# One Hymba layer: mLSTM, sparse attention, sliding-window attention and output projection

A Trainium2 kernel in Tile, and a series of changes to it. Each change is traced through the code, then its result is given.

The kernel loads `x` in 128-token by 512-column tiles, transposes them on PE into `hTh` and a remainder `hTl`, and forms each projection as three float32r products that stand in for one float32 product. `g0_all` runs the first weight group over eight trips of two `k` blocks, while later groups stream through the `raw`, `wh` and `wl` tiles of `ws`. Python generators, stepped as lanes, emit the mLSTM, compressed, selected and sliding-window attention work between those matmuls. Most intermediates take one of the 46 "u" slots, and PSUM is shared by four `wk` buffers and four `acc` buffers of one bank each. The framework derives the semaphores from the reads and writes of each tile, and a tile holds its slot from its first write to its last use.

## The inputs

The reference program's inputs, by name, type and shape:

~~~text
x: float32 [1, 512, 2048]
norm_g: float32 [1, 2048]
w_in: float32 [1, 2048, 8224]
w_out: float32 [1, 2048, 2048]
cmp_pe_k: float32 [1, 32, 64]
cmp_w1_k: float32 [1, 2048, 64]
cmp_w2_k: float32 [1, 64, 64]
cmp_pe_v: float32 [1, 32, 64]
cmp_w1_v: float32 [1, 2048, 64]
cmp_w2_v: float32 [1, 64, 64]
mlstm_conv_w: float32 [1, 4, 2048]
mlstm_conv_b: float32 [1, 2048]
mlstm_i_bias: float32 [1, 4]
mlstm_f_bias: float32 [1, 4]
mlstm_norm_g: float32 [1, 1024]
swa_sinks: float32 [1, 8]
final_norm_g: float32 [2048]
~~~

## The kernel

This version passes the check below. Parts that the changes do not touch are left out, as marked.

~~~python
from contextlib import ExitStack
import numpy as np
import concourse.bass as bass
import concourse.tile as tile
from concourse import mybir
from concourse._compat import with_exitstack
import concourse._compat as _compat
def _warn_once_fixed(msg, *args, **kwargs):
    kwargs.pop("level", None)
    pass
_compat.warn_once_per_call_stack = _warn_once_fixed
_compat.log.warn_once_per_call_stack = _warn_once_fixed
try:
    import concourse.bass as _b
    _b.log.warn_once_per_call_stack = _warn_once_fixed
except Exception:
    pass
F32 = mybir.dt.float32
F32R = mybir.dt.float32r
AF = mybir.ActivationFunctionType
OP = mybir.AluOpType
AX = mybir.AxisListType
T, D, P = 512, 2048, 128
NU = 46
PA, PC, PT, PH, PB_, PQ, PN, PE_ = 4, 4, 4, 4, 6, 4, 2, 2
KT = D // P
NT = T // P
EPS = 1e-6
NEG = -1.0e30
C_ID, C_DM, C_CM, C_CP, C_CS, C_VA, C_TR, C_SL, C_N = 0, 128, 640, 896, 1024, 1152, 1156, 1668, 2180
def make_consts():
    c = np.zeros((P, C_N), np.float32)
    p = np.arange(P)[:, None]
    c[:, C_ID:C_DM] = np.eye(P)
    dist = 384 + p - np.arange(512)[None]
    c[:, C_DM:C_CM] = np.where(dist >= 0, -dist, NEG)
    dist = 128 + p - np.arange(256)[None]
    c[:, C_CM:C_CP] = np.where((dist >= 0) & (dist < 128), -dist, NEG)
    t = (np.arange(NT)[None] * P + p)
    i = np.arange(32)
    vis = (i[None, None] * 16 + 31 <= t[:, :, None]) & (i < 31)
    c[:, C_CP:C_CS] = np.where(vis, 0.0, NEG).reshape(P, 128)
    c[:, C_CS:C_VA] = np.where(p <= np.arange(P)[None], 0.0, NEG)
    c[:, C_VA:C_TR] = vis.any(-1)
    c[:, C_TR:C_SL] = p <= np.arange(512)[None]
    for h in range(4):
        c[h, C_SL + h * P:C_SL + (h + 1) * P] = 1.0
    return c
@with_exitstack
def hymba_layer(ctx, tc, x, norm_g, w_in, w_out, pe_k, w1_k, w2_k, pe_v, w1_v, w2_v, conv_w, conv_b,
                i_bias, f_bias, mnorm_g, sinks, final_g, consts, out):
    nc = tc.nc
    PE, ACT, DVE, POOL, SP = nc.tensor, nc.scalar, nc.vector, nc.gpsimd, nc.sync
    cp = ctx.enter_context(tc.tile_pool(name="cp", bufs=1))
    big = ctx.enter_context(tc.tile_pool(name="big", bufs=8))
    ws = ctx.enter_context(tc.tile_pool(name="ws", bufs=3))
    ar = ctx.enter_context(tc.tile_pool(name="ar", bufs=NU))
    sm = ctx.enter_context(tc.tile_pool(name="sm", bufs=4))
    ps = ctx.enter_context(tc.tile_pool(name="ps", bufs=4, space=bass.MemoryType.PSUM))
    ctx.enter_context(tc.manual_schedule())
    def U(name, dt=F32):
        return ar.tile([P, 516], dt, tag="u", name=name)
    rot = {"acc": 0, "wk": 0}
    def WK(name):
        return ps.tile([P, 512], F32, tag="wk", bufs=4, name=name)
    def ACC(name):
        rot["acc"] = (rot["acc"] + 1) % 4
        return ps.tile([P, 512], F32, tag=f"acc{rot['acc']}", bufs=1, name=name)
    def S(name, n, bufs=4):
        return sm.tile([P, n], F32, tag=name, bufs=bufs, name=name)
    def f(ap):
        return ap.bitcast(F32)
    epst = cp.tile([P, 1], F32, name="epst")
    DVE.memset(epst, EPS)
    def rsqrt(y, q, n_mean, tag):
        n = q.shape[-1]
        s = S(tag + "s", n, 2)
        v = S(tag + "v", n, 2)
        t = S(tag + "t", n, 2)
        ACT.activation(s, q, AF.Sqrt, scale=1.0 / n_mean, bias=epst)
        DVE.tensor_scalar(v, q, 1.0 / n_mean, EPS, op0=OP.mult, op1=OP.add)
        DVE.reciprocal(y, s)
        if n == 1:
            DVE.scalar_tensor_tensor(t, v, y, y, op0=OP.mult, op1=OP.mult)
        else:
            DVE.tensor_mul(t, v, y)
            DVE.tensor_mul(t, t, y)
        DVE.tensor_scalar(t, t, -0.5, 1.5, op0=OP.mult, op1=OP.add)
        DVE.tensor_mul(y, y, t)
    def hilo(src, hi, lo, hi_eng=None):
        if hi_eng is DVE:
            DVE.tensor_copy(hi, src)
        else:
            ACT.copy(hi, src)
        DVE.tensor_tensor(lo, src, f(hi), op=OP.subtract)
    def hilo2(src, hi, lo):
        ACT.copy(hi, src)
        later(lambda: DVE.tensor_tensor(lo, src, f(hi), op=OP.subtract))
    RAW, WH, WL = {}, {}, {}
    class Group:
        def __init__(self, name, w, segs, mode, evac, kps=2):
            self.name, self.w, self.segs, self.mode, self.evac, self.kps = name, w, segs, mode, evac, kps
            self.n = sum(b - a for a, b in segs)
    def dma_piece(g, i, eng=None):
        kps = g.kps
        raw = ws.tile([P, kps, g.n], F32, tag="raw", bufs=3, name="raw")
        o = 0
        for a, b in g.segs:
            src = g.w[i * kps * P:(i + 1) * kps * P, a:b]
            SP.dma_start(raw[:, :, o:o + b - a], src.rearrange("(k p) c -> p k c", p=P))
            o += b - a
        RAW[g.name, i] = raw
    def split_piece(g, i):
# ... lines 114 to 116 left out
        for j in range(0, g.kps, per):
            t = {}
            def hi_(j=j, t=t):
# ... lines 120 to 122 left out
                else:
                    t["h"] = ws.tile([P, per, g.n], F32R, tag="wh", bufs=6, name="wh")
                    t["l"] = ws.tile([P, per, g.n], F32R, tag="wl", bufs=6, name="wl")
# ... lines 126 to 131 left out
            def lo_(j=j, t=t):
                for q in range(per):
                    k = i * g.kps + j + q
                    if g.mode == "O":
                        DVE.tensor_tensor(t["l"][:, q], raw[:, j + q], f(t["h"][:, q]), op=OP.subtract)
                    else:
                        DVE.scalar_tensor_tensor(t["l"][:, q], raw[:, j + q], gcol[:, k:k + 1], f(t["h"][:, q]),
                                                 op0=OP.mult, op1=OP.subtract)
                    WH[g.name, k] = t["h"][:, q]
                    WL[g.name, k] = t["l"][:, q]
# ... lines 142 to 146 left out
    def later(fn, n=1):
        tasks.append((clock[0] + n, fn))
    def step():
        clock[0] += 1
        for tk in [tk for tk in tasks if tk[0] <= clock[0]]:
            tasks.remove(tk)
            tk[1]()
        for l in list(lanes):
            try:
                next(l)
            except StopIteration:
                lanes.remove(l)
    def pause(n):
        for _ in range(n):
            yield
    def start(gen):
        lanes.append(gen)
        return gen
    def finish(*gens):
        while any(g in lanes for g in gens):
            step()
    ident = cp.tile([P, P], F32, name="ident")
    gcol = cp.tile([P, KT], F32, name="gcol")
    ngrow = U("ngrow")
    ACT.dma_start(ident, consts[:, C_ID:C_DM])
    POOL.dma_start(ngrow[:KT, :P], norm_g[0].rearrange("(k p) -> k p", p=P))
    idle = cp.tile([P, 512], mybir.dt.bfloat16, name="idle")
    DVE.memset(idle, 0.0)
    def spin(n):
        p = WK("spin")
        for _ in range(n):
            PE.matmul(p, idle[:, :P], idle, start=True, stop=True)
    g0 = Group("g0", w_in[0], [(896, 1024), (1152, 1304), (7584, 7712), (4888, 4896)], "T", None)
    X = {}
    def load_x(t, c, a=0, b=4):
        if a == 0:
            X.setdefault(t, {})[c] = U(f"x{t}_{c}")
        SP.dma_start(X[t][c][:, a * P:b * P], x[0, t * P:(t + 1) * P, c * 512 + a * P:c * 512 + b * P])
    hTh = [big.tile([P, 4, T], F32R, tag="b4", name=f"hTh{c}") for c in range(4)]
    hTl = [big.tile([P, 4, T], F32R, tag="b4", name=f"hTl{c}") for c in range(4)]
    def HH(k, a=0, b=T):
        return hTh[k // 4][:, k % 4, a:b]
    def HL(k, a=0, b=T):
        return hTl[k // 4][:, k % 4, a:b]
    B = {}
    G0H, G0L, G0R = {}, {}, {}
    def g0_dma(i, engs=(SP, SP, SP)):
        raw = ws.tile([P, 2, 416], F32, tag="raw", bufs=3, name="raw")
        for j in ((0, 1), (1, 2)) if i == 0 else ((0, 2),):
            o = 0
            for eng, (a, b) in zip((*engs, POOL), g0.segs):
                src = w_in[0, (2 * i + j[0]) * P:(2 * i + j[1]) * P, a:b].rearrange("(k p) c -> p k c", p=P)
                eng.dma_start(raw[:, j[0]:j[1], o:o + b - a], src)
                o += b - a
        G0R[i] = raw
    def g0_split(i):
        raw = G0R.pop(i)
        for j in range(2):
            k = 2 * i + j
            hi, lo = U("g0h", F32R), U("g0l", F32R)
            ACT.activation(hi[:, :416], raw[:, j], AF.Copy, scale=gcol[:, k:k + 1])
            DVE.scalar_tensor_tensor(lo[:, :416], raw[:, j], gcol[:, k:k + 1], f(hi[:, :416]),
                                     op0=OP.mult, op1=OP.subtract)
            G0H[k], G0L[k] = hi, lo
    rcol, rhalf = cp.tile([P, NT], F32, name="rcol"), cp.tile([P, NT], F32, name="rhalf")
    xssq = cp.tile([P, 4 * NT], F32, name="xssq")
    def x_square(t, c):
        junk = U("junk")
        ACT.activation(junk[:, :512], X[t].pop(c)[:, :512], AF.Square, accum_out=xssq[:, 4 * t + c:4 * t + c + 1])
    def x_rms():
        v = S("xq", NT, 2)
        DVE.tensor_reduce(v, xssq.rearrange("p (t c) -> p t c", c=4), axis=AX.X, op=OP.add)
        rsqrt(rcol, v, D, "x")
        DVE.tensor_scalar(rhalf, rcol, 0.5, None, op0=OP.mult)
    def x_transpose(t, c, a=0, b=4):
        p = WK("xT")
        for q in range(a, b):
            PE.transpose(p[:, q * P:(q + 1) * P], X[t][c][:, q * P:(q + 1) * P], ident)
        pv = p.rearrange("p (b t) -> p b t", b=4)[:, a:b]
        hi = hTh[c][:, a:b, t * P:(t + 1) * P]
        ACT.copy(hi, pv)
        DVE.tensor_tensor(hTl[c][:, a:b, t * P:(t + 1) * P], pv, f(hi), op=OP.subtract)
    load_x(0, 0, 0, 2)
    g0_dma(0, (ACT, SP, ACT))
    warm = S("warm", 1)
    ACT.activation(warm, epst, AF.Sqrt)
    for t in (1, 2, 3):
        load_x(t, 0, 0, 2)
    g0_dma(1, (SP, SP, ACT))
    for t in range(NT):
        load_x(t, 0, 2, 4)
    g0_dma(2)
    for t in range(NT):
        load_x(t, 1)
    spin(8)
    p = WK("gT")
    PE.transpose(p[:, :KT], ngrow[:KT, :P], ident[:KT, :KT])
    ACT.copy(gcol, p[:, :KT])
    VG = {}
    accs = {}
    def g0_mm(t, k):
        if k == 0:
            accs[t] = ACC("acc")
        acc, s = accs[t], (t * P, (t + 1) * P)
        PE.matmul(acc[:, :416], HH(k, *s), G0H[k][:, :416], start=(k == 0), stop=False)
        PE.matmul(acc[:, :416], HL(k, *s), G0H[k][:, :416], start=False, stop=False)
        PE.matmul(acc[:, :416], HH(k, *s), G0L[k][:, :416], start=False, stop=(k == KT - 1))
    def g0_evac(t):
        VG[t] = U(f"vg{t}")
        ACT.activation(VG[t][:, :416], accs[t][:, :416], AF.Copy, scale=rcol[:, t:t + 1])
    def g0_all(dma_next, split_next):
        need = {4 * h + t: (t, 0, 2 * h, 2 * h + 2) for h in range(2) for t in range(NT)}
        need.update({8 * c + t: (t, c) for c in range(1, 4) for t in range(NT)})
        x_transpose(*need[0])
        spin(3)
        g0_split(0)
        x_transpose(*need[1])
        g0_dma(3)
        for h in range(8):
            c, j = h // 2, h % 2
            if h in (1, 3):
                for t in range(NT):
                    load_x(t, (h + 3) // 2)
            if h == 4:
                load_params()
            if h == 7:
                x_rms()
            for t in range(NT):
                if 4 * h + t + 2 in need:
                    x_transpose(*need[4 * h + t + 2])
                if h < 7 and t == 1:
                    g0_split(h + 1)
                    if h + 4 < 8:
                        g0_dma(h + 4)
                    else:
                        dma_next()
                if h == 7 and t in (0, 1):
                    split_next(t)
                if j == (0 if c == 3 else 1):
                    x_square(t, c)
                g0_mm(t, 2 * h)
                g0_mm(t, 2 * h + 1)
                if t == 3:
                    for k in (2 * h, 2 * h + 1):
                        del G0H[k], G0L[k]
                if h == 7:
                    g0_evac(t)
        start(r_rows())
    def r_rows():
        for _ in range(4):
            yield
        p = WK("rbc")
        for t in range(NT):
            PE.matmul(p[:, t * P:(t + 1) * P], rcol[:, t:t + 1].to_broadcast([P, P]), ident, start=True, stop=True)
        B["R"] = U("R")
        ACT.copy(B["R"][:, :512], p)
    def scaled(dst, acc):
        DVE.tensor_tensor(dst, acc, B["R"][:, :512], op=OP.mult)
    dmast = cp.tile([P, 512], F32, name="dmast")
    cmast = cp.tile([P, 256], F32, name="cmast")
    cpmask = cp.tile([P, 128], F32, name="cpmask")
    csmask = cp.tile([P, 128], F32, name="csmask")
    visany = cp.tile([P, 4], F32, name="visany")
    sel, tri, prow = U("sel"), U("tri"), U("prow")
    bias8 = cp.tile([P, 8], F32, name="bias8")
    sinkb = cp.tile([P, 8], F32, name="sinkb")
    nsink = cp.tile([P, 8], F32, name="nsink")
    pcol = cp.tile([P, 120], F32, name="pcol")
    w2k = cp.tile([64, 128], F32, name="w2k")
    w2v = cp.tile([64, 64], F32, name="w2v")
    def load_params():
        POOL.dma_start(sel[:4, :512], consts[:4, C_SL:C_N])
        POOL.dma_start(tri[:, :512], consts[:, C_TR:C_SL])
        POOL.dma_start(bias8[:, 0:4], i_bias[0:1, :].to_broadcast([P, 4]))
        POOL.dma_start(bias8[:, 4:8], f_bias[0:1, :].to_broadcast([P, 4]))
        POOL.dma_start(prow[0:64, :P], conv_w[0].rearrange("i (c p) -> (i c) p", p=P))
        POOL.dma_start(prow[64:80, :P], conv_b[0].rearrange("(c p) -> c p", p=P))
        POOL.dma_start(prow[80:88, :P], mnorm_g[0].rearrange("(c p) -> c p", p=P))
        POOL.dma_start(prow[88:104, :P], pe_k[0].rearrange("(l a) d -> l (a d)", a=2))
        POOL.dma_start(prow[104:120, :P], pe_v[0].rearrange("(l a) d -> l (a d)", a=2))
        for tl, a, b in ((csmask, C_CS, C_VA), (dmast, C_DM, C_CM), (cmast, C_CM, C_CP), (cpmask, C_CP, C_CS),
                         (visany, C_VA, C_TR)):
            POOL.dma_start(tl, consts[:, a:b])
        POOL.dma_start(sinkb, sinks[0:1, :].to_broadcast([P, 8]))
        for o in (0, 64):
            POOL.dma_start(w2k[:, o:o + 64], w2_k[0])
        POOL.dma_start(w2v, w2_v[0])
    def gates():
        p = WK("pT")
        PE.transpose(p[:, :120], prow[:120, :P], ident[:120, :120])
        ACT.copy(pcol, p[:, :120])
        DVE.tensor_scalar(nsink, sinkb, -1.0, None, op0=OP.mult)
        g = cp.tile([P, 4, 8], F32, name="gif")
        for t in range(4):
            DVE.tensor_add(g[:, t], VG[t][:, 408:416], bias8)
        fp = g[:, :, 4:8]
        def W(name):
            return cp.tile([P, 4, 4], F32, name=name)
# ... lines 345 to 356 left out
        lfh, lfl, trir = cp.tile([P, 4, 4], F32R, name="lfh"), cp.tile([P, 4, 4], F32R, name="lfl"), U("trir", F32R)
        hilo(lf, lfh, lfl)
        ACT.copy(trir[:, :512], tri[:, :512])
        for _ in range(5):
            yield
        bp, ip = WK("bp"), WK("ip")
        for i in range(4):
            for q, l in enumerate((lfh, lfl)):
                PE.matmul(bp[:4, i * P:], l[:, i, :], trir[:, :512 - i * P], start=(i == 0 and q == 0),
                          stop=(i == 3 and q == 1))
        for i in range(4):
            PE.transpose(ip[:4, i * P:(i + 1) * P], g[:, i, 0:4], ident)
        brow, arow, c0, c1 = U("brow"), U("arow"), U("cm0"), U("cm1")
        ACT.copy(brow[:4, :512], bp[:4])
        DVE.tensor_tensor(arow[:4, :512], ip[:4], brow[:4, :512], op=OP.subtract)
        yield
        src, dst = arow, c0
        d = 1
        while d < T:
            DVE.tensor_copy(dst[:4, :d], src[:4, :d])
            DVE.tensor_tensor(dst[:4, d:512], src[:4, d:512], src[:4, :512 - d], op=OP.max)
            src, dst = dst, (c1 if dst is c0 else c0)
            d *= 2
            yield
        negm, emr = U("negm"), U("emr")
        DVE.tensor_scalar(negm[:4, :512], src[:4, :512], 0.0, -1.0, op0=OP.max, op1=OP.mult)
        nmh, nml, B["sel"] = U("nmh", F32R), U("nml", F32R), U("selr", F32R)
        for tl in (nmh, nml, B["sel"]):
            POOL.memset(f(tl[:, :512]), 0.0)
        hilo(negm[:4, :512], nmh[:4, :512], nml[:4, :512])
        ACT.copy(B["sel"][:4, :512], sel[:4, :512])
        DVE.tensor_tensor(emr[:4, :512], negm[:4, :512], brow[:4, :512], op=OP.subtract)
        ACT.activation(emr[:4, :512], emr[:4, :512], AF.Exp)
        yield
        p = WK("acp")
        for i in range(4):
            PE.transpose(p[:, 4 * i:4 * i + 4], arow[:4, i * P:(i + 1) * P], ident[:4, :4])
        for i in range(4):
            PE.transpose(p[:, 16 + 4 * i:20 + 4 * i], emr[:4, i * P:(i + 1) * P], ident[:4, :4])
        cols = cp.tile([P, 32], F32, name="gcols")
        ACT.copy(cols, p[:, :32])
        B["a"] = lambda i, h: cols[:, 4 * i + h:4 * i + h + 1]
        B["e"] = lambda i, h: cols[:, 16 + 4 * i + h:17 + 4 * i + h]
        B["negm"] = (nmh, nml)
    def ev_bv(pair):
        B["v", pair] = {}
        def ev(t, acc):
            hi = U("vh", F32R)[:, :516].rearrange("p (h e) -> p h e", h=2)
            lo = U("vl", F32R)[:, :516].rearrange("p (h e) -> p h e", h=2)
            av = acc.rearrange("p (h e) -> p h e", h=2)
            r = rcol[:, t:t + 1]
            ACT.activation(hi[:, :, :256], av, AF.Copy, scale=r)
            later(lambda: DVE.scalar_tensor_tensor(lo[:, :, :256], av, r, f(hi[:, :, :256]), op0=OP.mult,
                                                   op1=OP.subtract), 2)
            DVE.memset(f(hi[:, :, 256:]), 1.0)
            DVE.memset(f(lo[:, :, 256:]), 0.0)
            B["v", pair][t] = (hi, lo)
        return ev
    def ev_qk(h):
        xs = {}
        def ev(c, acc):
            xs[c] = U("cx")
            scaled(xs[c][:, :512], acc)
            if c == 3:
                B["head", h] = start(head(h, xs))
        return ev
    def conv(h, c, xc, qk):
        yield from pause(2 * c)
        ct = 2 * h + c if c < 2 else 8 + 2 * h + c - 2
        y = U("cy")
        ACT.activation(y[:, :512], xc[:, :512], AF.Identity, scale=pcol[:, 48 + ct:49 + ct],
# ... lines 428 to 436 left out
        yield
        hi, lo = U("qkh", F32R), U("qkl", F32R)
        ACT.copy(hi[:, :512], y[:, :512])
        yield
        DVE.tensor_tensor(lo[:, :512], y[:, :512], f(hi[:, :512]), op=OP.subtract)
        qk[c] = (hi, lo)
    def head(h, xs):
        qk = {}
        for c in range(4):
            start(conv(h, c, xs.pop(c), qk))
        yield from pause(4)
        mb = WK("mb")
        for q in range(2):
            PE.matmul(mb, B["sel"][:, h * P:(h + 1) * P], B["negm"][q][:, :512], start=(q == 0), stop=(q == 1))
        yield
        d4, off = U("d4"), [U("off0"), U("off1")]
        offv = [off[0][:, 0:384], off[1][:, 0:256], off[1][:, 256:384], None]
        for i in range(4):
            DVE.scalar_tensor_tensor(d4[:, i * P:(i + 1) * P], mb[:, i * P:(i + 1) * P], B["a"](i, h), csmask,
                                     op0=OP.add, op1=OP.min)
            if i < 3:
                ACT.activation(offv[i], mb[:, (i + 1) * P:], AF.Exp, bias=B["a"](i, h))
        yield
        ACT.activation(d4[:, :512], d4[:, :512], AF.Exp)
        while len(qk) < 4:
            yield
        yield from pause(PQ)
        PH, PL = [], []
        for i in range(4):
            sp = WK("sp")
            n = 512 - i * P
            mm = []
            for c in range(2):
# ... lines 470 to 472 left out
                mm += [(kh[:, ks], qh[:, qs]), (kh[:, ks], ql[:, qs]), (kl[:, ks], qh[:, qs])]
            for j, (a, b) in enumerate(mm):
                PE.matmul(sp[:, :n], a, b, start=(j == 0), stop=(j == 5))
            yield
# ... lines 477 to 507 left out
    def ev_bo(pair):
        ssq = S("bssq", 8, 2)
        def ev(t, acc):
            hb = B["hb", pair, t]
            th = U("bth")
            ACT.activation(th[:, :512], acc, AF.Tanh, scale=rhalf[:, t:t + 1])
            later(lambda: DVE.scalar_tensor_tensor(hb[:, :512], th[:, :512], 1.0, hb[:, :512], op0=OP.add,
                                                   op1=OP.mult), 2)
            if t == 3:
                B["hbT", pair] = start(hb_post(pair, ssq))
        return ev
# ... lines 519 to 547 left out
    MIX = {}
    def ev_bz(pair):
        def ev(c, acc):
            z = U("zf")
            scaled(z[:, :512], acc)
            start(bz_post(pair, c, z))
        return ev
    def bz_post(pair, c, z):
        th = U("zth")
        ACT.activation(th[:, :512], z[:, :512], AF.Tanh, scale=0.5)
        yield from pause(1 + 2 * c)
        DVE.scalar_tensor_tensor(z[:, :512], th[:, :512], 1.0, z[:, :512], op0=OP.add, op1=OP.mult)
        o = B.pop(("hbTt", pair, c))
        DVE.tensor_mul(z[:, :512], o[:, :512], z[:, :512])
        yield from mix_parts(4 + 4 * pair + c, z)
    def mix_parts(k, z):
        yield
        hi, lo = U("mixh", F32R), U("mixl", F32R)
        ACT.copy(hi[:, :512], z[:, :512])
        yield
        DVE.tensor_tensor(lo[:, :512], z[:, :512], f(hi[:, :512]), op=OP.subtract)
        MIX[k] = (hi, lo)
    Q2, K2, Z = {}, {}, {}
    def ev_q(nm):
        def ev(c, acc):
            qf = U("qf")
            scaled(qf[:, :512], acc)
            B["q", nm, c] = start(q_split(nm, c, qf))
        return ev
    def q_split(nm, c, qf):
        for q in range(2):
            h = 2 * c + q
            t = U("q2", F32R)
            sc = 2.0 ** (h - 2)
            a, b = slice(64 * q, 64 * q + 64), slice(64 - 64 * q, 128 - 64 * q)
            ACT.activation(t[a, :512], qf[a, :512], AF.Copy, scale=sc)
            yield
            DVE.scalar_tensor_tensor(t[b, :512], qf[a, :512], sc, f(t[a, :512]), op0=OP.mult, op1=OP.subtract)
            Q2[nm, h] = t
    def ev_z(nm):
        def ev(c, acc):
            z = U("z")
            scaled(z[:, :512], acc)
            start(z_silu(nm, c, z))
        return ev
    def z_silu(nm, c, z):
        th = U("zth")
        ACT.activation(th[:, :512], z[:, :512], AF.Tanh, scale=0.5)
        yield
        DVE.scalar_tensor_tensor(z[:, :512], th[:, :512], 1.0, z[:, :512], op0=OP.add, op1=OP.mult)
        Z[nm, c] = z
    def k_dup(nm, kf):
        for g in range(2):
            hi, lo = U("k2h", F32R), U("k2l", F32R)
            rows = slice(64 * g, 64 * g + 64)
            for o in (0, 64):
                ACT.copy(hi[o:o + 64, :512], kf[rows, :512])
            yield
            for o in (0, 64):
                DVE.tensor_tensor(lo[o:o + 64, :512], kf[rows, :512], f(hi[rows, :512]), op=OP.subtract)
            K2[nm, g] = (hi, lo)
            yield
    KV = {}
    def ev_kv(c, acc):
        t = U("kvf")
        scaled(t[:, :512], acc)
        nm = ("kc", "vc", "ks", "kw")[c]
        KV[nm] = t
        if c >= 2:
            start(k_dup(nm, t))
        if c == 1:
            B["cmp"] = start(compress())
    def ev_ck(c, acc):
        t = U("kvf")
        scaled(t[:, :512], acc)
        B["ck"] = start(k_dup("ck", t))
    kcc = [cp.tile([P, 64], F32R, name=f"kcc{g}") for g in range(2)]
    vbd = [cp.tile([P, 256], F32, name=f"vbd{g}") for g in range(2)]
    PCT = {}
# ... lines 627 to 684 left out
    gsig = cp.tile([P, 4, 24], F32, name="gsig")
    def cmp_soft(g):
# ... lines 687 to 703 left out
        DVE.tensor_reduce(mx, s3, axis=AX.X, op=OP.max)
        DVE.tensor_tensor(s3, s3, mx[:, :, None].to_broadcast([P, 16, 32]), op=OP.subtract)
        for hh in range(4):
            ACT.activation(s[:, hh * P:(hh + 1) * P], s[:, hh * P:(hh + 1) * P], AF.Exp,
# ... lines 708 to 713 left out
        gv = gsig.rearrange("p t (h b) -> p h t b", b=3)[:, 4 * g:4 * g + 4, :, 0]
        DVE.tensor_tensor(wv, gv, visany[:, None, :].to_broadcast([P, 4, 4]), op=OP.mult)
        DVE.tensor_mul(w, w, sm_)
        pc = U("pc")
        DVE.tensor_tensor(pc[:, :512].rearrange("p (t h i) -> p h t i", h=4, t=4),
                          sv, wv[:, :, :, None].to_broadcast([P, 4, 4, 32]), op=OP.mult)
        yield from pause(PT)
        p = WK("pct")
        for t in range(4):
            PE.transpose(p[:, t * P:(t + 1) * P], pc[:, t * P:(t + 1) * P], ident)
        yield
        o = U("pct")
        ACT.copy(o[:, :512], p)
        PCT[g] = o
    PB = {0: (1, 384), 1: (2, 0), 2: (1, 0), 3: (0, 0)}
    TB = {0: (0, 0), 1: (1, 0), 2: (2, 0), 3: (1, 384)}
    ready, done = {}, {}
    def a_scores():
        while B["cmp"] in lanes:
            yield
        for t in range(4):
            ACT.activation(gsig[:, t], VG[t][:, 256:280], AF.Tanh, scale=0.5)
        DVE.tensor_scalar(gsig, gsig, 0.5, 0.5, op0=OP.mult, op1=OP.add)
        yield
        while any(B["q", "a", c] in lanes for c in range(4)):
            yield
        for _ in range(3):
            yield
        n = 0
        for pr in range(4):
            if pr % 2 == 0:
                yield from cmp_soft(pr // 2)
            for br, nm in ((1, "ks"), (2, "kw")):
                while n >= 2 and n - 2 not in done:
                    yield
                hs = (2 * pr, 2 * pr + 1)
                pt = {h: [U("pp") for _ in range(3)] for h in hs}
                st = {h: (S("nmx", 4), S("sum", 4)) for h in hs}
                for j in (3, 2, 1, 0):
                    for h in hs:
                        nk = P * (j + 1)
                        kh, kl = K2[nm, h // 4]
                        sp = WK("sc")
                        q2 = Q2["a", h][:, j * P:(j + 1) * P]
                        PE.matmul(sp[:, :nk], q2, kh[:, :nk], start=True, stop=False)
                        PE.matmul(sp[:, :nk], q2, kl[:, :nk], start=False, stop=True)
                        u, o = PB[j]
                        b = pt[h][u][:, o:o + nk]
                        DVE.tensor_tensor_reduce(b, sp[:, :nk], dmast[:, 512 - nk:], scale=-(2.0 ** -(h + 1)),
                                                 scalar=3.0e38, op0=OP.add, op1=OP.min, accum_out=st[h][0][:, j:j + 1])
                        later(lambda b=b, h=h, j=j, st=st: ACT.activation(
                            b, b, AF.Exp, scale=-1.0, bias=st[h][0][:, j:j + 1], accum_out=st[h][1][:, j:j + 1]))
                        yield
                yield from pause(PE_)
                for h in hs:
                    w = S("wgt", 4)
                    DVE.reciprocal(w, st[h][1])
                    DVE.tensor_mul(w, w, gsig[:, :, 3 * h + br])
                    for j in (3, 2, 1, 0):
                        nk = P * (j + 1)
                        u, o = PB[j]
                        b = pt[h][u][:, o:o + nk]
                        DVE.tensor_scalar(b, b, w[:, j:j + 1], None, op0=OP.mult)
                    yield
                ready[n] = pt
                n += 1
    def a_out():
        n = 0
        for pr in range(4):
            hs = (2 * pr, 2 * pr + 1)
            g = pr // 2
            ob = None
            for br, vo in ((1, 0), (2, 128)):
                while n not in ready:
                    yield
                pt = ready.pop(n)
                yield from pause(PA)
                tt = {h: [None] * 3 for h in hs}
                for h in hs:
                    for u in range(3):
                        p = WK("pT")
                        w = 0
                        for i in ((0,), (1, 3), (2,))[u]:
                            for j in range(i, 4):
                                pu, po = PB[j]
                                PE.transpose(p[:, w:w + P], pt[h][pu][:, po + i * P:po + (i + 1) * P], ident)
                                w += P
                        tt[h][u] = U("ptT")
                        (ACT.copy if u != 1 else DVE.tensor_copy)(tt[h][u][:, :w], p[:, :w])
                        yield
                yield
                yield
                if br == 1:
                    ob = WK("oT")
                    for q in range(2):
                        o = (pr % 2) * 128 + 64 * q
                        PE.matmul(ob[64 * q:64 * q + 64], vbd[g][:, o:o + 64], PCT[g][:, :512],
                                  start=True, stop=False, skip_group_check=True)
                for i in range(4):
                    u, o = TB[i]
                    for q, h in enumerate(hs):
                        PE.matmul(ob[64 * q:64 * q + 64, i * P:], VG[i][:, vo + 64 * g:vo + 64 * g + 64],
                                  tt[h][u][:, o:o + 512 - i * P], start=False, stop=(br == 2 and i == 3),
                                  skip_group_check=True)
                done[n] = True
                n += 1
                yield
            y_out("a", pr, ob)
    def y_out(nm, pr, ob):
        z = Z.pop((nm, pr))
        DVE.scalar_tensor_tensor(z[:, :512], ob, 0.5, z[:, :512], op0=OP.mult, op1=OP.mult)
        start(mix_parts((0 if nm == "a" else 12) + pr, z))
        for h in (2 * pr, 2 * pr + 1):
            Q2.pop((nm, h))
    cready, cdone = {}, {}
    def c_scores():
        while any(B["q", "c", c] in lanes for c in range(4)) or B["ck"] in lanes:
            yield
        for _ in range(3):
            yield
        for pr in range(4):
            while pr >= 2 and pr - 2 not in cdone:
                yield
            hs = (2 * pr, 2 * pr + 1)
            g = pr // 2
            pt = {h: [U("cpp") for _ in range(2)] for h in hs}
            st = {h: (S("nmx", 4), S("sum", 4)) for h in hs}
            kh, kl = K2["ck", g]
            for jj in range(2):
                for h in hs:
                    sp = WK("csc")
                    for j in (2 * jj, 2 * jj + 1):
# ... lines 846 to 860 left out
                    yield
            yield from pause(PE_)
            for h in hs:
                es, w = S("es", 4), S("wgt", 4)
                ACT.activation(es, st[h][0], AF.Exp, bias=sinkb[:, h:h + 1])
                yield
                DVE.tensor_add(w, st[h][1], es)
                DVE.reciprocal(w, w)
                for j in range(4):
                    nk = 128 if j == 0 else 256
                    o = 256 * (j % 2) + 256 - nk
                    b = pt[h][j // 2][:, o:o + nk]
                    DVE.tensor_scalar(b, b, w[:, j:j + 1], None, op0=OP.mult)
                yield
            cready[pr] = pt
    def c_out():
        blocks = [(0, 0), (1, 0), (1, 1), (2, 1), (2, 2), (3, 2), (3, 3)]
        for pr in range(4):
            while pr not in cready:
                yield
            hs = (2 * pr, 2 * pr + 1)
            g = pr // 2
            pt = cready.pop(pr)
            yield from pause(PC)
            tt = {h: [None, None] for h in hs}
            for h in hs:
                for u in range(2):
                    p = WK("cpT")
                    bl = blocks[4 * u:4 * u + 4]
                    for n, (j, i) in enumerate(bl):
                        o = 256 * (j % 2) + 128 * (i - j + 1)
                        PE.transpose(p[:, n * P:(n + 1) * P], pt[h][j // 2][:, o:o + P], ident)
                    tt[h][u] = U("cptT")
                    w = len(bl) * P
                    (ACT.copy if u == 0 else DVE.tensor_copy)(tt[h][u][:, :w], p[:, :w])
                    yield
            yield
            yield
            ob = WK("coT")
            for n, (j, i) in enumerate(blocks):
                for q, h in enumerate(hs):
                    PE.matmul(ob[64 * q:64 * q + 64, j * P:(j + 1) * P], VG[i][:, 280 + 64 * g:344 + 64 * g],
                              tt[h][n // 4][:, (n % 4) * P:(n % 4 + 1) * P], start=(i < j or j == 0), stop=(i == j),
                              skip_group_check=True)
            cdone[pr] = True
            yield
            y_out("c", pr, ob)
    w0 = w_in[0]
    def qk_segs(h):
        return [(1816 + 256 * h, 2072 + 256 * h), (2840 + 256 * h, 3096 + 256 * h)]
    groups = [
        Group("bv0", w0, [(3864, 4376)], "T", ev_bv(0)),
# ... lines 913 to 929 left out
    Y, XR = {}, {}
    yssq = cp.tile([P, 16], F32, name="yssq")
    def ev_out(n):
        def ev(t, acc):
            y = Y[t][:, n]
            DVE.tensor_tensor(y, acc, XR[n][:, t], op=OP.add)
# ... lines 936 to 960 left out
    def y_scale(t, n):
        yield
        yield
        y = Y[t][:, n]
        DVE.tensor_mul(y, y, FG[:, n])
        if n == 2:
            B["yb", t] = cp.tile([P, 1], F32, name=f"yb{t}")
            DVE.tensor_reduce(B["yb", t], yssq[:, 4 * t:4 * t + 3], axis=AX.X, op=OP.add)
            DVE.tensor_scalar(B["yb", t], B["yb", t], 1.0 / D, EPS, op0=OP.mult, op1=OP.add)
    outs = [Group(f"out{n}", w_out[0], [(n * 512, n * 512 + 512)], "O", ev_out(n)) for n in range(4)]
    TAIL = 8
    def lhs(g, k, c):
        wh, wl = WH[g.name, k], WL[g.name, k]
        if g.mode == "F":
            s = slice(c * P, (c + 1) * P)
            return [(wh[:, s], HH(k)), (wh[:, s], HL(k)), (wl[:, s], HH(k))]
        if g.mode == "T":
            h, l = HH(k, c * P, (c + 1) * P), HL(k, c * P, (c + 1) * P)
        else:
            mh, ml = MIX[k]
            h, l = mh[:, c * P:(c + 1) * P], ml[:, c * P:(c + 1) * P]
        return [(h, wh), (h, wl), (l, wh)]
    pieces = [(g, i) for g in groups + outs for i in range(KT // g.kps)]
    ahead = iter(range(5))
    def dma_next():
        dma_piece(*pieces[next(ahead)])
    def split_next(i):
        his, los = split_piece(*pieces[i])
        for fn in his + los:
            fn()
        dma_next()
# ... lines 992 to 994 left out
    FG = None
    def mms(g, k, c):
        n = T if g.mode == "F" else g.n
        for q, (a, b) in enumerate(lhs(g, k, c)):
            PE.matmul(accs[c][:, :n], a, b, start=(k == 0 and q == 0), stop=(k == KT - 1 and q == 2))
    def todo_split(pos):
        if pos >= len(pieces):
            return []
        his, los = split_piece(*pieces[pos])
        return his + los
    for pos, (g, i) in enumerate(pieces):
        np_ = KT // g.kps
        nct = g.n // P if g.mode == "F" else NT
        if i == 0:
# ... lines 1009 to 1011 left out
            if g.name == "out0":
                hTh.clear()
                hTl.clear()
                FG = big.tile([P, 4, 512], F32, tag="b4", name="fg")
                POOL.dma_start(FG, final_g.rearrange("(o c n) -> o c n", o=1, c=4).to_broadcast([P, 4, 512]))
                for t in range(4):
                    Y[t] = big.tile([P, 4, 512], F32, tag="b4", name="y")
            if g.mode == "O":
                n = int(g.name[3])
                XR[n] = big.tile([P, 4, 512], F32, tag="b4", name="xr")
# ... lines 1022 to 1060 left out
_INS = ['x', 'norm_g', 'w_in', 'w_out', 'cmp_pe_k', 'cmp_w1_k', 'cmp_w2_k', 'cmp_pe_v', 'cmp_w1_v', 'cmp_w2_v',
        'mlstm_conv_w', 'mlstm_conv_b', 'mlstm_i_bias', 'mlstm_f_bias', 'mlstm_norm_g', 'swa_sinks', 'final_norm_g']
def kernel(**inputs):
# ... lines 1064 to 1070 left out
    for name in _INS + ["consts"]:
        a = make_consts() if name == "consts" else _np.ascontiguousarray(inputs[name])
        arrays[f"in_{name}_dram"] = a
        args.append(nc.dram_tensor(f"in_{name}_dram", a.shape, _mybir.dt.from_np(a.dtype), kind="ExternalInput").ap())
    args.append(nc.dram_tensor("out_0_dram", (1, T, D), _mybir.dt.float32, kind="ExternalOutput").ap())
# ... lines 1076 to 1080 left out
~~~

## The check

Each version is built for the chip and then run in the instruction-level simulator with its race detector on. The run must end, and the outputs must be finite and agree with the reference within bounds. A version can fail by a data race (a PSUM bank conflict among them), a semaphore race, a deadlock, NaN or inf, wrong values, a read of memory that it has not written, or a refusal by the build. The simulator fills memory that was never written with NaN and refuses most reads of bytes that still belong to an earlier tile. Tile gives a tile its slot at its first write; tiles of one tag take their slots in the order in which the code first writes them, while other ready work may be reordered; a deadlock over slots is found when the kernel is built.

## Change 1, to the kernel above

~~~diff
--- before.py
+++ after.py
@@ -272,8 +272,9 @@
             if h == 7:
                 x_rms()
             for t in range(NT):
-                if 4 * h + t + 2 in need:
-                    x_transpose(*need[4 * h + t + 2])
+                ahead = (t + 1, c) if j == 0 and t < 3 else (0, c + 1) if j == 1 and t == 3 and c < 3 else None
+                if ahead and h > 0:
+                    x_transpose(*ahead)
                 if h < 7 and t == 1:
                     g0_split(h + 1)
                     if h + 4 < 8:
~~~

In `g0_all`, the `need` table no longer decides which `x_transpose` call runs in each loop step; an `ahead` tuple computed from `t`, `c` and `j` does, and it is acted on only when `h > 0`. Two things are to be checked: whether every block of `hTh` and `hTl` is written before `g0_mm` reads it, and whether each `X[t][c]` is transposed before `x_square` pops it.

Before the loop, `x_transpose(*need[0])` and `x_transpose(*need[1])` run with `(0, 0, 0, 2)` and `(1, 0, 0, 2)`. They fill blocks 0 and 1 of `hTh[0]` and `hTl[0]` for token columns 0 to 255. In trip `h = 0` the tuple `ahead` is `(1, 0)`, `(2, 0)` and `(3, 0)` for `t` of 0, 1 and 2, and `if ahead and h > 0:` drops all three. At `t = 2`, `g0_mm(2, 0)` begins with `HH(0, 256, 384)`, which is `hTh[0][:, 0, 256:384]`. No instruction has written those columns, so this matmul reads unwritten memory.

Trip 1 yields only `(0, 1)`, at `t = 3`. Blocks 2 and 3 of chunk 0 therefore stay empty for every token, but their reads come later.

`x_square(t, c)` pops chunk 0 in trip 1. `X[2][0]` and `X[3][0]` leave untransposed, and `X[0][0]` and `X[1][0]` half transposed. Chunks 1 to 3 are transposed one step before use and popped afterwards. The first break is the read of `hTh[0]` at `t = 2`.

Verdict: it reads memory that it has not written, or goes out of bounds.

Result: the version read memory that it had not written, or went out of bounds.

~~~text
RuntimeError: Attempt to read data for sbuf tensor hTh0_84 (id: 11) accessed memory that's uninitialized
~~~

## Change 2, to the kernel above

~~~diff
--- before.py
+++ after.py
@@ -169,7 +169,7 @@
     gcol = cp.tile([P, KT], F32, name="gcol")
     ngrow = U("ngrow")
     ACT.dma_start(ident, consts[:, C_ID:C_DM])
-    POOL.dma_start(ngrow[:KT, :P], norm_g[0].rearrange("(k p) -> k p", p=P))
+    ACT.dma_start(ngrow[:KT, :P], norm_g[0].rearrange("(k p) -> k p", p=P))
     idle = cp.tile([P, 512], mybir.dt.bfloat16, name="idle")
     DVE.memset(idle, 0.0)
     def spin(n):
@@ -178,10 +178,9 @@
             PE.matmul(p, idle[:, :P], idle, start=True, stop=True)
     g0 = Group("g0", w_in[0], [(896, 1024), (1152, 1304), (7584, 7712), (4888, 4896)], "T", None)
     X = {}
-    def load_x(t, c, a=0, b=4):
-        if a == 0:
-            X.setdefault(t, {})[c] = U(f"x{t}_{c}")
-        SP.dma_start(X[t][c][:, a * P:b * P], x[0, t * P:(t + 1) * P, c * 512 + a * P:c * 512 + b * P])
+    def load_x(t, c):
+        X.setdefault(t, {})[c] = U(f"x{t}_{c}")
+        SP.dma_start(X[t][c][:, :512], x[0, t * P:(t + 1) * P, c * 512:(c + 1) * 512])
     hTh = [big.tile([P, 4, T], F32R, tag="b4", name=f"hTh{c}") for c in range(4)]
     hTl = [big.tile([P, 4, T], F32R, tag="b4", name=f"hTl{c}") for c in range(4)]
     def HH(k, a=0, b=T):
@@ -192,12 +191,11 @@
     G0H, G0L, G0R = {}, {}, {}
     def g0_dma(i, engs=(SP, SP, SP)):
         raw = ws.tile([P, 2, 416], F32, tag="raw", bufs=3, name="raw")
-        for j in ((0, 1), (1, 2)) if i == 0 else ((0, 2),):
-            o = 0
-            for eng, (a, b) in zip((*engs, POOL), g0.segs):
-                src = w_in[0, (2 * i + j[0]) * P:(2 * i + j[1]) * P, a:b].rearrange("(k p) c -> p k c", p=P)
-                eng.dma_start(raw[:, j[0]:j[1], o:o + b - a], src)
-                o += b - a
+        o = 0
+        for eng, (a, b) in zip((*engs, POOL), g0.segs):
+            src = w_in[0, i * 2 * P:(i + 1) * 2 * P, a:b].rearrange("(k p) c -> p k c", p=P)
+            eng.dma_start(raw[:, :, o:o + b - a], src)
+            o += b - a
         G0R[i] = raw
     def g0_split(i):
         raw = G0R.pop(i)
@@ -218,26 +216,24 @@
         DVE.tensor_reduce(v, xssq.rearrange("p (t c) -> p t c", c=4), axis=AX.X, op=OP.add)
         rsqrt(rcol, v, D, "x")
         DVE.tensor_scalar(rhalf, rcol, 0.5, None, op0=OP.mult)
-    def x_transpose(t, c, a=0, b=4):
+    def x_transpose(t, c):
         p = WK("xT")
-        for q in range(a, b):
-            PE.transpose(p[:, q * P:(q + 1) * P], X[t][c][:, q * P:(q + 1) * P], ident)
-        pv = p.rearrange("p (b t) -> p b t", b=4)[:, a:b]
-        hi = hTh[c][:, a:b, t * P:(t + 1) * P]
+        for b in range(4):
+            PE.transpose(p[:, b * P:(b + 1) * P], X[t][c][:, b * P:(b + 1) * P], ident)
+        pv = p.rearrange("p (b t) -> p b t", b=4)
+        hi = hTh[c][:, :, t * P:(t + 1) * P]
         ACT.copy(hi, pv)
-        DVE.tensor_tensor(hTl[c][:, a:b, t * P:(t + 1) * P], pv, f(hi), op=OP.subtract)
-    load_x(0, 0, 0, 2)
-    g0_dma(0, (ACT, SP, ACT))
+        DVE.tensor_tensor(hTl[c][:, :, t * P:(t + 1) * P], pv, f(hi), op=OP.subtract)
+    load_x(0, 0)
+    g0_dma(0, (SP, SP, ACT))
     warm = S("warm", 1)
     ACT.activation(warm, epst, AF.Sqrt)
     for t in (1, 2, 3):
-        load_x(t, 0, 0, 2)
-    g0_dma(1, (SP, SP, ACT))
-    for t in range(NT):
-        load_x(t, 0, 2, 4)
-    g0_dma(2)
+        load_x(t, 0)
+    g0_dma(1)
     for t in range(NT):
         load_x(t, 1)
+    g0_dma(2)
     spin(8)
     p = WK("gT")
     PE.transpose(p[:, :KT], ngrow[:KT, :P], ident[:KT, :KT])
@@ -249,31 +245,29 @@
             accs[t] = ACC("acc")
         acc, s = accs[t], (t * P, (t + 1) * P)
         PE.matmul(acc[:, :416], HH(k, *s), G0H[k][:, :416], start=(k == 0), stop=False)
-        PE.matmul(acc[:, :416], HL(k, *s), G0H[k][:, :416], start=False, stop=False)
-        PE.matmul(acc[:, :416], HH(k, *s), G0L[k][:, :416], start=False, stop=(k == KT - 1))
+        PE.matmul(acc[:, :416], HH(k, *s), G0L[k][:, :416], start=False, stop=False)
+        PE.matmul(acc[:, :416], HL(k, *s), G0H[k][:, :416], start=False, stop=(k == KT - 1))
     def g0_evac(t):
         VG[t] = U(f"vg{t}")
         ACT.activation(VG[t][:, :416], accs[t][:, :416], AF.Copy, scale=rcol[:, t:t + 1])
     def g0_all(dma_next, split_next):
-        need = {4 * h + t: (t, 0, 2 * h, 2 * h + 2) for h in range(2) for t in range(NT)}
-        need.update({8 * c + t: (t, c) for c in range(1, 4) for t in range(NT)})
-        x_transpose(*need[0])
+        x_transpose(0, 0)
         spin(3)
         g0_split(0)
-        x_transpose(*need[1])
         g0_dma(3)
         for h in range(8):
             c, j = h // 2, h % 2
             if h in (1, 3):
                 for t in range(NT):
-                    load_x(t, (h + 3) // 2)
+                    load_x(t, c + 2)
             if h == 4:
                 load_params()
             if h == 7:
                 x_rms()
             for t in range(NT):
-                if 4 * h + t + 2 in need:
-                    x_transpose(*need[4 * h + t + 2])
+                ahead = (t + 1, c) if j == 0 and t < 3 else (0, c + 1) if j == 1 and t == 3 and c < 3 else None
+                if ahead and h > 0:
+                    x_transpose(*ahead)
                 if h < 7 and t == 1:
                     g0_split(h + 1)
                     if h + 4 < 8:
@@ -285,6 +279,8 @@
                 if j == (0 if c == 3 else 1):
                     x_square(t, c)
                 g0_mm(t, 2 * h)
+                if ahead and h == 0:
+                    x_transpose(*ahead)
                 g0_mm(t, 2 * h + 1)
                 if t == 3:
                     for k in (2 * h, 2 * h + 1):
@@ -381,8 +377,6 @@
         negm, emr = U("negm"), U("emr")
         DVE.tensor_scalar(negm[:4, :512], src[:4, :512], 0.0, -1.0, op0=OP.max, op1=OP.mult)
         nmh, nml, B["sel"] = U("nmh", F32R), U("nml", F32R), U("selr", F32R)
-        for tl in (nmh, nml, B["sel"]):
-            POOL.memset(f(tl[:, :512]), 0.0)
         hilo(negm[:4, :512], nmh[:4, :512], nml[:4, :512])
         ACT.copy(B["sel"][:4, :512], sel[:4, :512])
         DVE.tensor_tensor(emr[:4, :512], negm[:4, :512], brow[:4, :512], op=OP.subtract)
@@ -447,7 +441,7 @@
         yield from pause(4)
         mb = WK("mb")
         for q in range(2):
-            PE.matmul(mb, B["sel"][:, h * P:(h + 1) * P], B["negm"][q][:, :512], start=(q == 0), stop=(q == 1))
+            PE.matmul(mb, B["sel"][:4, h * P:(h + 1) * P], B["negm"][q][:4, :512], start=(q == 0), stop=(q == 1))
         yield
         d4, off = U("d4"), [U("off0"), U("off1")]
         offv = [off[0][:, 0:384], off[1][:, 0:256], off[1][:, 256:384], None]
~~~

The change loads and transposes `x` in whole 512-column chunks, reorders the prologue DMAs and the `g0_mm` products, and contracts the `mb` matmul over four rows without zero fills. Two things are to be checked: whether every `hTh` and `hTl` block is written before `g0_mm` reads it, and whether rows 0 to 3 of `nmh`, `nml` and `B["sel"]` hold everything `mb` needs.

`x_transpose(0, 0)` runs before the loop and writes all four blocks of chunk 0 for token tile 0. In trip 0, the call under `if ahead and h == 0:` stands between `g0_mm(t, 0)` and `g0_mm(t, 1)` and transposes `(1, 0)`, `(2, 0)`, `(3, 0)`, each one step before its reader. Trips 1, 3 and 5 issue `(0, c + 1)` at `t = 3`. Trips 2, 4 and 6 issue `(t + 1, c)` for `t` of 0 to 2. That makes 1 + 3 + 3 + 9 = 16 calls, all tiles of four chunks, each ahead of the first `g0_mm` on it. The loads cover 512 columns each, with chunks 2 and 3 issued at `h` of 1 and 3.

`hilo` writes `nmh[:4, :512]` and `nml[:4, :512]`, and `ACT.copy` writes `B["sel"][:4, :512]` from the 512 columns between `C_SL` and `C_N`. Row `h` of the selector holds ones in columns `h * P` to `(h + 1) * P`, and its other three rows hold zeros there. Contracting four rows therefore puts row `h` of `negm` on all 128 output partitions, which is all that `mb` needs.

Verdict: it passes the check.

Result: the version passed the check.

## Change 3, to the kernel above

~~~diff
--- before.py
+++ after.py
@@ -381,8 +381,6 @@
         negm, emr = U("negm"), U("emr")
         DVE.tensor_scalar(negm[:4, :512], src[:4, :512], 0.0, -1.0, op0=OP.max, op1=OP.mult)
         nmh, nml, B["sel"] = U("nmh", F32R), U("nml", F32R), U("selr", F32R)
-        for tl in (nmh, nml, B["sel"]):
-            POOL.memset(f(tl[:, :512]), 0.0)
         hilo(negm[:4, :512], nmh[:4, :512], nml[:4, :512])
         ACT.copy(B["sel"][:4, :512], sel[:4, :512])
         DVE.tensor_tensor(emr[:4, :512], negm[:4, :512], brow[:4, :512], op=OP.subtract)
@@ -447,7 +445,7 @@
         yield from pause(4)
         mb = WK("mb")
         for q in range(2):
-            PE.matmul(mb, B["sel"][:, h * P:(h + 1) * P], B["negm"][q][:, :512], start=(q == 0), stop=(q == 1))
+            PE.matmul(mb, B["sel"][:4, h * P:(h + 1) * P], B["negm"][q][:4, :512], start=(q == 0), stop=(q == 1))
         yield
         d4, off = U("d4"), [U("off0"), U("off1")]
         offv = [off[0][:, 0:384], off[1][:, 0:256], off[1][:, 256:384], None]
~~~

The change removes the POOL memsets of `nmh`, `nml` and `B["sel"]` and limits both operands of the `mb` matmul to their first four partitions. Two things are to be checked: whether rows 0 to 3 of all three tiles are fully written before `head` reads them, and whether no remaining instruction reads their rows from 4 upward.

`DVE.tensor_scalar` writes `negm[:4, :512]`. `hilo(negm[:4, :512], nmh[:4, :512], nml[:4, :512])` then copies it on ACT into `nmh` and subtracts on DVE into `nml`, each over 4 rows and 512 columns. `ACT.copy(B["sel"][:4, :512], sel[:4, :512])` fills the selector from a load of `consts[:4, C_SL:C_N]`, where 2180 - 1668 is 512. `B["negm"]` is set on the last line of `gates`, so the lookup in `head` comes after all three writes in the code. Rows 0 to 3 are complete at the read.

In `gates`, every line from the creation of the three tiles onward is printed, and the instructions there touch them only as `[:4, :512]`. In `head`, the `mb` product takes `B["sel"][:4, h * P:(h + 1) * P]` and `B["negm"][q][:4, :512]`, so it contracts 4 partitions where it used to contract 128.

The 124 rows left out held zeros in all three tiles and added nothing. Row `h` of the selector is the only one with ones in that column block, so `mb` receives the same sum and meets no unwritten row.

Verdict: it passes the check.

Result: the version passed the check.

## Change 4, to the kernel above

~~~diff
--- before.py
+++ after.py
@@ -231,13 +231,11 @@
     warm = S("warm", 1)
     ACT.activation(warm, epst, AF.Sqrt)
     for t in (1, 2, 3):
-        load_x(t, 0, 0, 2)
-    g0_dma(1, (SP, SP, ACT))
-    for t in range(NT):
-        load_x(t, 0, 2, 4)
-    g0_dma(2)
+        load_x(t, 0)
+    g0_dma(1)
     for t in range(NT):
         load_x(t, 1)
+    g0_dma(2)
     spin(8)
     p = WK("gT")
     PE.transpose(p[:, :KT], ngrow[:KT, :P], ident[:KT, :KT])
~~~

In the prologue, `x` tiles 1 to 3 of chunk 0 are loaded whole, the loop of second-half loads is removed, `g0_dma(1)` uses its default engines, and `g0_dma(2)` follows the chunk 1 loads. Two things are to be checked: whether all 512 columns of every `X[t][0]` are loaded before `x_transpose` and `x_square` read them, and whether the `raw` slots still match the `g0_split` order.

`load_x(0, 0, 0, 2)` stays as it was and loads columns 0 to 255 of `X[0][0]`. The edited loop covers `t` of 1, 2 and 3 only. The removed loop over `range(NT)` held `load_x(t, 0, 2, 4)`, which covered `t` of 0, so columns 256 to 511 of `X[0][0]` are never written. `need[4]` is `(0, 0, 2, 4)`, and trip 0 reaches it at `t = 2`, where `4 * h + t + 2` is 4. That `x_transpose` passes `X[0][0][:, 256:384]` and `X[0][0][:, 384:512]` through PE into `p[:, 256:512]`.

The tile sits in a fresh slot whose unwritten bytes the simulator fills with NaN. All 128 x 256 = 32768 values of the `xT` result are therefore NaN when `ACT.copy(hi, pv)` takes them. `x_square(0, 0)` would meet the same hole in trip 1, after this.

`g0_dma(0)`, `g0_dma(1)` and `g0_dma(2)` still fill the three `raw` slots in index order. `g0_dma(3)` follows `g0_split(0)`, so the weight side holds.

Verdict: it produces NaN or inf.

Result: the version produced NaN or inf.

~~~text
NonfiniteError: xT_230 has 32768 nan elements, 100%
~~~
